# A change to a kernel

A Trainium2 kernel in Tile for eight cores. Each change is traced through the code before it is run; then its result is given, and at the end why.

## The inputs

From the reference program:

~~~python
D_MODEL = 4096
BATCH = 1
SEQ = 512
DEPTH = 1
N_MIXERS = 2
HEAD_DIM = 64
N_Q_HEADS = D_MODEL // HEAD_DIM
N_KV_HEADS = N_Q_HEADS // 8
GROUP = N_Q_HEADS // N_KV_HEADS
ATTN_INNER = N_Q_HEADS * HEAD_DIM
KV_DIM = N_KV_HEADS * HEAD_DIM
ATTN_IN_COLS = 2 * ATTN_INNER + 2 * KV_DIM
WINDOW = 128
BLOCK = 128
CONV_INNER = D_MODEL
CONV_WIDTH = 31
CONV_IN_COLS = 3 * CONV_INNER
N_ATTN_LAYERS = (DEPTH + N_MIXERS - 1) // N_MIXERS
N_CONV_LAYERS = DEPTH // N_MIXERS
EPS = 1e-5
kernel_name = "hybrid_swa_sink_conformer_conv"
_drawn_inputs = setup_float32
def setup_float32(seed: int = 0) -> dict:
    key = jax.random.key(0)
    ks = jax.random.split(key, 18)
    nrm = jax.random.normal
    NA, NC = N_ATTN_LAYERS, N_CONV_LAYERS
    return {
        "x": nrm(ks[0], (BATCH, SEQ, D_MODEL), jnp.float32),
        "norm_g": 1.0 + 0.01 * nrm(ks[1], (DEPTH, D_MODEL), jnp.float32),
        "attn_w_in": nrm(ks[2], (NA, D_MODEL, ATTN_IN_COLS), jnp.float32) * D_MODEL ** -0.5,
        "attn_b_in": 0.01 * nrm(ks[3], (NA, ATTN_IN_COLS), jnp.float32),
        "attn_sinks": 0.5 * nrm(ks[4], (NA, N_Q_HEADS), jnp.float32),
        "attn_w_out": nrm(ks[5], (NA, ATTN_INNER, D_MODEL), jnp.float32) * ATTN_INNER ** -0.5,
        "attn_b_out": 0.01 * nrm(ks[6], (NA, D_MODEL), jnp.float32),
        "conv_w_in": nrm(ks[7], (NC, D_MODEL, CONV_IN_COLS), jnp.float32) * D_MODEL ** -0.5,
        "conv_b_in": 0.01 * nrm(ks[8], (NC, CONV_IN_COLS), jnp.float32),
        "conv_dw_w": nrm(ks[9], (NC, CONV_WIDTH, CONV_INNER), jnp.float32) * CONV_WIDTH ** -0.5,
        "conv_dw_b": 0.01 * nrm(ks[10], (NC, CONV_INNER), jnp.float32),
        "conv_ln_g": 1.0 + 0.01 * nrm(ks[11], (NC, CONV_INNER), jnp.float32),
        "conv_ln_b": 0.01 * nrm(ks[12], (NC, CONV_INNER), jnp.float32),
        "conv_w_out": nrm(ks[13], (NC, CONV_INNER, D_MODEL), jnp.float32) * CONV_INNER ** -0.5,
        "conv_b_out": 0.01 * nrm(ks[14], (NC, D_MODEL), jnp.float32),
        "final_g": 1.0 + 0.01 * nrm(ks[15], (D_MODEL,), jnp.float32),
    }
def setup_float32(seed=0):
    import zlib
    import numpy as np
    out = dict(_drawn_inputs(seed))
    spreads = {}
    factors = {'norm_g': 8.0,
     'attn_b_in': 8.0,
     'attn_sinks': 64.0,
     'attn_b_out': 200.0,
     'final_g': 180.856}
    for name, (base, spread) in spreads.items():
        noise = np.random.default_rng([zlib.crc32(name.encode()), seed]).standard_normal(out[name].shape)
        drawn = base * np.exp(spread * noise) if base else spread * noise
        out[name] = __import__('jax').numpy.asarray(drawn.astype(out[name].dtype))
    for name, factor in factors.items():
        out[name] = (out[name] * factor).astype(out[name].dtype)
    return out
def setup_inputs():
    return {k: jnp.asarray(v).astype(jnp.bfloat16) for k, v in setup_float32(0).items()}
~~~

## The kernel

This version passes the check below.

~~~python
from concourse import bass, mybir
from concourse.replica_groups import PhysicalAddress, get_dma_mask_from_physical, logical_to_physical_core_id
BF = mybir.dt.bfloat16
F16 = mybir.dt.float16
F32 = mybir.dt.float32
ALU = mybir.AluOpType
ACTF = mybir.ActivationFunctionType
AX = mybir.AxisListType
PSUM = bass.MemoryType.PSUM
ALL8 = ("core_a", "core_b", "hbm")
GROUPS = [list(range(8))]
EPS = 1e-5
D = 4096
NEG = -1.0e30
XSCALE = 2.0 ** -6
def _root_route(arm):
    first = arm.logical - arm.logical % 8
    root = PhysicalAddress.from_phys(logical_to_physical_core_id(first))
    masks = [get_dma_mask_from_physical(logical_to_physical_core_id(first + r), root.phys) for r in range(8)]
    return root, masks
def input_shard_spec():
    return {
        "attn_sinks": (None, ALL8),
        "attn_w_out": (None, None, ALL8),
        "attn_b_out": (None, ALL8),
        "final_g": (ALL8,),
    }
def kernel(tc, ins, outs):
    nc = tc.nc
    x = ins["x"][0]
    w_in = ins["attn_w_in"][0]
    b_in = ins["attn_b_in"][0]
    w_out = ins["attn_w_out"][0]
    b_out = ins["attn_b_out"]
    sinks = ins["attn_sinks"]
    norm_g = ins["norm_g"]
    final_g = ins["final_g"]
    out = outs[0]
    pid_act = nc.scalar.partition_id()
    wv = w_in.rearrange("(k p) c -> p k c", p=128)
    wo = w_out.rearrange("(k p) c -> p k c", p=128)
    from contextlib import ExitStack
    with ExitStack() as es:
        const = es.enter_context(tc.sbuf_pool(name="const", bufs=1))
        big = es.enter_context(tc.sbuf_pool(name="big", bufs=1))
        wpool = es.enter_context(tc.sbuf_pool(name="wpool", bufs=16))
        sqp = es.enter_context(tc.sbuf_pool(name="sqp", bufs=1))
        xgp = es.enter_context(tc.sbuf_pool(name="xgp", bufs=1))
        kvp = es.enter_context(tc.sbuf_pool(name="kvp", bufs=1))
        small = es.enter_context(tc.sbuf_pool(name="small", bufs=4))
        work = es.enter_context(tc.sbuf_pool(name="work", bufs=2))
        accp = es.enter_context(tc.psum_pool(name="accp", bufs=5))
        sp = es.enter_context(tc.psum_pool(name="sp", bufs=2))
        ptp = es.enter_context(tc.psum_pool(name="ptp", bufs=1))
        es.enter_context(tc.manual_schedule(engines={mybir.EngineType.PE}))
        warm = const.tile([128, 512], BF, name="warm")
        nc.vector.memset(warm[:], 0.0)
        warm_ps = ptp.tile([128, 512], F32, name="pt_ps")
        for _ in range(8):
            nc.tensor.matmul(warm_ps[:], lhsT=warm[:, 0:128], rhs=warm[:], start=True, stop=True)
        xg = xgp.tile([128, 32, 512], F16, name="xg", offset=0)
        wkv = kvp.tile([128, 32, 128], BF, name="wkv", offset=0)
        def load_kv(k0, k1, eng, pid):
            eng.dma_start(wkv[:, k0:k1, 0:64], wv[:, k0:k1, bass.ds(pid * 64 + 4096, 64)])
            eng.dma_start(wkv[:, k0:k1, 64:128], wv[:, k0:k1, bass.ds(pid * 64 + 4608, 64)])
        def load_w(g, base, eng, pid, splits=((0, 4),)):
            t = wpool.tile([128, 4, 512], BF, name="w")
            for a, b in splits:
                eng.dma_start(t[:, a:b, :], wv[:, 4 * g + a:4 * g + b, bass.ds(pid * 512 + base, 512)])
            return t
        wQ = []
        load_kv(0, 4, nc.scalar, pid_act)
        wQ.append(load_w(0, 0, nc.scalar, pid_act, ((0, 1), (1, 4))))
        gT_b = const.tile([128, 1, 32], BF, name="gT_b")
        nc.sync.dma_start_transpose(gT_b[:], norm_g[0].rearrange("(k p) -> k p", p=128))
        gT = const.tile([128, 32], F32, name="gT")
        nc.vector.tensor_scalar(gT[:], gT_b[:, 0, :], XSCALE, None, ALU.mult)
        sq_acc = sqp.tile([128, 2, 512], F32, name="sq_acc", offset=0)
        kgroups = [(0, 1), (1, 2), (2, 4)] + [(4 * i, 4 * i + 4) for i in range(1, 8)]
        pid = None
        nsq = 0
        with tc.sbuf_pool(name="stage", bufs=3) as stage:
            for gi, (k0, k1) in enumerate(kgroups):
                n = k1 - k0
                xt = stage.tile([128, 4, 512], BF, name="xt")
                nc.sync.dma_start_transpose(xt[:, 0:n, :], x[:, 128 * k0:128 * k1])
                for k in range(k0, k1):
                    nc.vector.tensor_scalar(xg[:, k, :], xt[:, k - k0, :], gT[:, k:k + 1], None, ALU.mult)
                if k0 < 2:
                    nc.scalar.activation(sq_acc[:, k0:k1, :], xt[:, 0:n, :], ACTF.Square)
                else:
                    for a in range(0, n, 2):
                        sq = sqp.tile([128, 2, 512], F32, name=f"sq{nsq % 3}", offset=4096 * (1 + nsq % 3))
                        nsq += 1
                        nc.scalar.activation(sq[:], xt[:, a:a + 2, :], ACTF.Square)
                        nc.vector.tensor_tensor(sq_acc[:], sq_acc[:], sq[:], ALU.add)
                if k0 == 2:
                    pid = nc.sync.partition_id()
                    load_kv(4, 12, nc.sync, pid)
                elif k0 >= 4:
                    wQ.append(load_w(k0 // 4, 0, nc.sync, pid))
                    if k0 == 8:
                        load_kv(12, 32, nc.sync, pid)
        wZ = [load_w(g, 5120, nc.sync, pid) for g in range(8)]
        attn = es.enter_context(tc.sbuf_pool(name="attn", bufs=2))
        pid_g = nc.gpsimd.partition_id()
        bq_b = const.tile([128, 9], BF, name="bq_b")
        bias = const.tile([128, 9], F32, name="bias")
        bv = b_in.rearrange("(c p) -> p c", p=128)
        with nc.allow_non_contiguous_dma("per-partition biases"):
            nc.gpsimd.dma_start(bq_b[:, 0:4], bv[:, bass.ds(pid_g * 4, 4)])
            nc.gpsimd.dma_start(bq_b[:, 4:8], bv[:, bass.ds(pid_g * 4 + 40, 4)])
            bk = b_in.unsqueeze(1)
            nc.gpsimd.dma_start(bq_b[0:64, 8:9], bk[bass.ds(pid_g * 64 + 4096, 64), :])
            nc.gpsimd.dma_start(bq_b[64:128, 8:9], bk[bass.ds(pid_g * 64 + 4608, 64), :])
        sink_b = const.tile([128, 8], BF, name="sink_b")
        nc.gpsimd.dma_start(sink_b[:], sinks.broadcast_to([128, 8]))
        ident_f = const.tile([128, 128], F32, name="ident_f")
        nc.gpsimd.memset(ident_f[:], 0.0)
        nc.gpsimd.affine_select(out=ident_f[:], in_=ident_f[:], compare_op=ALU.not_equal, fill=1.0, base=0,
                                pattern=[[-1, 128]], channel_multiplier=1)
        ident_b = const.tile([128, 128], BF, name="ident_b")
        nc.gpsimd.tensor_copy(ident_b[:], ident_f[:])
        ones_b = const.tile([128, 128], BF, name="ones_b")
        nc.gpsimd.memset(ones_b[:], 1.0)
        eps_x = const.tile([128, 1], F32, name="eps_x")
        nc.gpsimd.memset(eps_x[:], EPS * XSCALE * XSCALE)
        eps_o = const.tile([128, 1], F32, name="eps_o")
        nc.gpsimd.memset(eps_o[:], EPS)
        mask = const.tile([128, 256], F32, name="mask")
        nc.gpsimd.memset(mask[:], 0.0)
        nc.gpsimd.affine_select(out=mask[:], in_=mask[:], compare_op=ALU.is_gt, fill=NEG, base=0,
                                pattern=[[1, 256]], channel_multiplier=-1)
        nc.gpsimd.affine_select(out=mask[:], in_=mask[:], compare_op=ALU.is_ge, fill=NEG, base=128,
                                pattern=[[-1, 256]], channel_multiplier=1)
        nc.gpsimd.tensor_copy(bias[:], bq_b[:])
        halfb = const.tile([128, 4], F32, name="halfb")
        nc.gpsimd.tensor_scalar(halfb[:], bias[:, 4:8], 0.5, None, ALU.mult)
        sink_f = const.tile([128, 8], F32, name="sink_f")
        nc.gpsimd.tensor_copy(sink_f[:], sink_b[:])
        kz = const.tile([128, 2, 512], F16, name="kz")
        nc.gpsimd.memset(kz[:], 0.0)
        vz = const.tile([128, 2, 4, 128], BF, name="vz")
        nc.gpsimd.memset(vz[:], 0.0)
        accA = [accp.tile([128, 512], F32, name="acc") for _ in range(5)]
        def mm_a(c, k):
            w = wkv[:, k, :] if c == 0 else wQ[k // 4][:, k % 4, 128 * (c - 1):128 * c]
            nc.tensor.matmul(accA[c][:], lhsT=w, rhs=xg[:, k, :], start=(k == 0), stop=(k == 31))
        KSEQ = 28
        for k in range(KSEQ):
            for c in range(5):
                mm_a(c, k)
        for k in range(KSEQ, 32):
            mm_a(0, k)
        sq1 = work.tile([128, 512], F32, name="t")
        nc.vector.tensor_tensor(sq1[:], sq_acc[:, 0, :], sq_acc[:, 1, :], ALU.add)
        sqh = work.tile([128, 512], BF, name="th")
        nc.vector.tensor_copy(sqh[:], sq1[:])
        sql = work.tile([128, 512], BF, name="th")
        nc.vector.tensor_tensor(sql[:], sq1[:], sqh[:], ALU.subtract)
        ssum_ps = ptp.tile([128, 512], F32, name="pt_ps")
        nc.tensor.matmul(ssum_ps[:], lhsT=ones_b[:], rhs=sqh[:], start=True, stop=False)
        nc.tensor.matmul(ssum_ps[:], lhsT=ones_b[:], rhs=sql[:], start=False, stop=True)
        std = work.tile([128, 512], F32, name="zb")
        nc.scalar.activation(std[:], ssum_ps[:], ACTF.Sqrt, bias=eps_x[:], scale=XSCALE * XSCALE / D)
        rstd_bc = const.tile([128, 512], F32, name="rstd_bc")
        nc.vector.reciprocal(rstd_bc[:], std[:])
        for c in range(1, 5):
            for k in range(KSEQ, 32):
                mm_a(c, k)
        qT = const.tile([128, 4, 512], F16, name="qT")
        kvT = const.tile([128, 512], BF, name="kvT")
        gate = const.tile([128, 4, 512], BF, name="gate")
        def scaled(ps):
            t = work.tile([128, 512], F32, name="t")
            nc.vector.tensor_tensor(t[:], ps[:], rstd_bc[:], ALU.mult)
            return t
        def evac_k():
            t = scaled(accA[0])
            nc.vector.tensor_scalar(kz[0:64, 0, :], t[0:64, :], bias[0:64, 8:9], None, ALU.add)
            nc.scalar.activation(kvT[:], t[:], ACTF.Identity, bias=bias[:, 8:9])
            nc.vector.tensor_copy(kz[64:128, 1, :], kz[0:64, 0, :])
        def evac_v():
            v_ps = ptp.tile([128, 4, 128], BF, name="pt_ps")
            for j in range(4):
                nc.tensor.transpose(v_ps[:, j, :], kvT[:, 128 * j:128 * j + 128], ident_b[:])
            nc.vector.tensor_copy(vz[:, 0, :, 0:64], v_ps[:, :, 64:128])
            nc.scalar.copy(vz[:, 1, :, 64:128], v_ps[:, :, 64:128])
        def evac_q(c):
            t = scaled(accA[1 + c])
            nc.scalar.activation(qT[:, c, :], t[:], ACTF.Identity, bias=bias[:, c:c + 1])
        z_ps, o_ps, att = {}, {}, {}
        def z_mm(c, k):
            if k == 0:
                z_ps[c] = accp.tile([128, 512], F32, name="acc")
            nc.tensor.matmul(z_ps[c][:], lhsT=wZ[k // 4][:, k % 4, 128 * c:128 * c + 128], rhs=xg[:, k, :],
                             start=(k == 0), stop=(k == 31))
        def z_gate(c):
            t = scaled(z_ps[c])
            th = work.tile([128, 512], BF, name="th")
            nc.scalar.activation(th[:], t[:], ACTF.Tanh, bias=halfb[:, c:c + 1], scale=0.5)
            zb = work.tile([128, 512], F32, name="zb")
            nc.gpsimd.tensor_scalar(zb[:], t[:], bias[:, 4 + c:5 + c], 0.5, ALU.add, ALU.mult)
            nc.vector.scalar_tensor_tensor(gate[:, c, :], th[:], 1.0, zb[:], ALU.add, ALU.mult)
        def scores(c, i):
            if i == 0:
                m = small.tile([128, 4, 2], F32, name="m")
                s_sb = attn.tile([128, 4, 2, 256], F32, name="s_sb")
                att[c] = m, s_sb
            m, s_sb = att[c]
            w = 128 if i == 0 else 256
            s_ps = sp.tile([128, 2, 256], F32, name="s_ps")
            nc.tensor.matmul(s_ps[:, :, 0:w], lhsT=qT[:, c, 128 * i:128 * i + 128],
                             rhs=kz[:, :, 128 * (i + 1) - w:128 * (i + 1)], start=True, stop=True)
            for h in range(2):
                nc.vector.tensor_tensor_reduce(
                    out=s_sb[:, i, h, 0:w], in0=s_ps[:, h, 0:w], in1=mask[:, 256 - w:256], scale=0.125,
                    scalar=sink_f[:, 2 * c + h:2 * c + h + 1], op0=ALU.add, op1=ALU.max, accum_out=m[:, i, h:h + 1])
        def softmax(c):
            m, s_sb = att[c]
            nm = small.tile([128, 4, 2], F32, name="nm")
            nc.vector.tensor_scalar(nm[:], m[:], -1.0, None, ALU.mult)
            es_ = small.tile([128, 4, 2], F32, name="es")
            nc.vector.tensor_tensor(es_[:], nm[:], sink_f[:, 2 * c:2 * c + 2].unsqueeze(1).broadcast_to([128, 4, 2]), ALU.add)
            nc.scalar.activation(es_[:], es_[:], ACTF.Exp)
            den = small.tile([128, 4, 2], F32, name="den")
            p = attn.tile([128, 4, 2, 256], BF, name="p")
            for h in range(2):
                for i in range(4):
                    w = 128 if i == 0 else 256
                    nc.scalar.activation(p[:, i, h, 0:w], s_sb[:, i, h, 0:w], ACTF.Exp, bias=nm[:, i, h:h + 1],
                                         accum_out=den[:, i, h:h + 1])
            rd = small.tile([128, 4, 2], F32, name="rd")
            for h in range(2):
                nc.vector.tensor_tensor(rd[:, :, h], den[:, :, h], es_[:, :, h], ALU.add)
                nc.vector.reciprocal(rd[:, :, h], rd[:, :, h])
                for i in range(4):
                    w = 128 if i == 0 else 256
                    nc.vector.tensor_scalar(p[:, i, h, 0:w], p[:, i, h, 0:w], rd[:, i, h:h + 1], None, ALU.mult)
            att[c] = p, []
        def transposed(c, h):
            p, pts = att[c]
            pt_ps = ptp.tile([128, 7, 128], BF, name="pt_ps")
            n = 0
            for i in range(4):
                for b in range(1 if i == 0 else 2):
                    nc.tensor.transpose(pt_ps[:, n, :], p[:, i, h, 128 * b:128 * b + 128], ident_b[:])
                    n += 1
            pt = attn.tile([128, 7, 128], BF, name=f"pt{h}")
            nc.scalar.copy(pt[:], pt_ps[:])
            pts.append(pt)
        def weighted(c):
            p, pts = att[c]
            o_ps[c] = accp.tile([128, 512], F32, name="acc")
            for i in range(4):
                parts = [(h, kb, 0 if i == 0 else 2 * i - 1 + (kb - i + 1)) for h in range(2)
                         for kb in range(max(i - 1, 0), i + 1)]
                for j, (h, kb, n) in enumerate(parts):
                    nc.tensor.matmul(o_ps[c][:, 128 * i:128 * i + 128], lhsT=vz[:, h, kb, :], rhs=pts[h][:, n, :],
                                     start=(j == 0), stop=(j == len(parts) - 1))
        every = [big.tile([128, 8, 1024], BF, name="every0"), sqp.tile([128, 8, 1024], BF, name="every1", offset=0)]
        mine = [big.tile([128, 1024], BF, name=f"mine{i}") for i in range(2)]
        def gated(c):
            nc.vector.tensor_tensor(mine[c // 2][:, 512 * (c % 2):512 * (c % 2) + 512], o_ps[c][:], gate[:, c, :], ALU.mult)
        def exchange(i):
            with tc.collective(replica_groups=GROUPS, shared_outs=[every[i][:]], sems=1) as cc:
                (recv,) = cc.sems
                inc = cc.remote_dma_broadcast_einops(every[i][:], mine[i][:], remote_sem=recv, repeat="R p f -> S p R f")
                cc.wait_inc(recv, inc, acquire=[every[i][:]])
        plan = {}
        def at(pos, fn, *args):
            plan.setdefault(pos, []).append((fn, args))
        evac_k()
        evac_q(0)
        at(4, evac_v)
        for c in range(4):
            base = 6 + 26 * c
            if c < 3:
                at(base, evac_q, c + 1)
            for i in range(4):
                at(base + 3 * i, scores, c, i)
            at(base + 9, softmax, c)
            at(base + 30, transposed, c, 0)
            at(base + 36, transposed, c, 1)
            at(base + 44, weighted, c)
            at(32 * c + 32, z_gate, c)
            at(base + 44, gated, c)
        at(6 + 26 + 44, exchange, 0)
        for n in range(129):
            for fn, args in plan.pop(n, ()):
                fn(*args)
            if n < 128:
                z_mm(n // 32, n % 32)
        assert not plan
        exchange(1)
        wO = []
        for r in range(8):
            t = wpool.tile([128, 4, 512], BF, name="w")
            nc.sync.dma_start(t[:], wo[:, 4 * r:4 * r + 4, :])
            wO.append(t)
        resid_b = const.tile([128, 4, 512], BF, name="resid_b")
        nc.sync.dma_start(resid_b[:], x.rearrange("(t p) c -> p t c", p=128)[:, :, bass.ds(pid * 512, 512)])
        bo_b = const.tile([128, 512], BF, name="bo_b")
        nc.sync.dma_start(bo_b[:], b_out.broadcast_to([128, 512]))
        fg_b = const.tile([128, 512], BF, name="fg_b")
        nc.sync.dma_start(fg_b[:], final_g[:].unsqueeze(0).broadcast_to([128, 512]))
        resid = kvp.tile([128, 4, 512], F32, name="resid", offset=0)
        for t in range(4):
            nc.gpsimd.tensor_tensor(resid[:, t, :], resid_b[:, t, :], bo_b[:], ALU.add)
        accO = [accp.tile([128, 512], F32, name="acc") for _ in range(4)]
        for t in range(4):
            for r in range(8):
                for j in range(2):
                    nc.tensor.matmul(accO[t][:], lhsT=every[0][:, r, 512 * j + 128 * t:512 * j + 128 * t + 128],
                                     rhs=wO[r][:, j, :], start=(r == 0 and j == 0), stop=False)
        got = [xgp.tile([128, 8, 257], F32, name=f"got{t}", offset=t * 8224) for t in range(4)]
        for t in range(4):
            nc.gpsimd.memset(got[t][:], 0.0)
        es.enter_context(tc.manual_schedule(engines={mybir.EngineType.DVE, mybir.EngineType.Activation}))
        cc = es.enter_context(tc.collective(replica_groups=GROUPS, shared_outs=[g[:] for g in got], sems=4))
        def produce(t):
            for r in range(8):
                for j in range(2):
                    nc.tensor.matmul(accO[t][:], lhsT=every[1][:, r, 512 * j + 128 * t:512 * j + 128 * t + 128],
                                     rhs=wO[r][:, 2 + j, :], start=False, stop=(r == 7 and j == 1))
            res = work.tile([128, 512], F32, name="t")
            nc.vector.tensor_tensor(res[:], accO[t][:], resid[:, t, :], ALU.add)
            send = work.tile([128, 512], F32, name="zb")[:, 0:257]
            sqo = work.tile([128, 512], BF, name="th")
            nc.scalar.activation(sqo[:], res[:], ACTF.Square, accum_out=send[:, 256:257])
            nc.vector.tensor_tensor(send[:, 0:256].bitcast(BF), res[:], fg_b[:], ALU.mult)
            for arm in tc.SwitchCoreId([mybir.EngineType.Pool], n=128):
                root, masks = _root_route(arm)
                rank = arm.logical % 8
                cc.remote_dma(got[t][:, rank, :], send, remote_sem=cc.sems[t], pid=root.pnc, routing_id=root.rid,
                              dma_engine_mask=masks[rank])
                if rank == 0:
                    cc.wait_inc(cc.sems[t], sum(m.bit_count() for m in masks), acquire=[got[t][:]])
        def normalise(t):
            ss = small.tile([128, 1], F32, name="ss")
            nc.vector.tensor_reduce(ss[:], got[t][:, :, 256:257].rearrange("p r o -> p (r o)"), AX.X, ALU.add)
            sd = small.tile([128, 1], F32, name="sd")
            nc.scalar.activation(sd[:], ss[:], ACTF.Sqrt, bias=eps_o[:], scale=1.0 / D)
            rs = small.tile([128, 1], F32, name="rs")
            nc.vector.reciprocal(rs[:], sd[:])
            gb = got[t][:].bitcast(BF)
            nc.vector.tensor_scalar(gb[:, 0:6, 0:512], gb[:, 0:6, 0:512], rs[:], None, ALU.mult)
            nc.scalar.activation(gb[:, 6:8, 0:512], gb[:, 6:8, 0:512], ACTF.Copy, scale=rs[:])
            nc.sync.dma_start(out[0, 128 * t:128 * t + 128, :].rearrange("p (r c) -> p r c", r=8), gb[:, :, 0:512])
        for t in range(4):
            produce(t)
            if t > 0:
                normalise(t - 1)
        normalise(3)
~~~

## The check

Each version is built for the chip and then run in the instruction-level simulator with its race detector on. The run must end, and the outputs must be finite and agree with the reference within bounds. A version can fail by a data race, a semaphore race, a deadlock, NaN or inf, wrong values, a read of memory that it has not written, or a refusal by the build. The simulator fills memory that was never written with NaN and refuses most reads of bytes that still belong to an earlier tile. Tile gives a tile its slot at its first write; tiles of one tag take their slots in the order in which the code first writes them, while other ready work may be reordered; a deadlock over slots is found when the kernel is built.

## Change 1, to the kernel above

~~~diff
--- before.py
+++ after.py
@@ -63,27 +63,30 @@
         def load_kv(k0, k1, eng, pid):
             eng.dma_start(wkv[:, k0:k1, 0:64], wv[:, k0:k1, bass.ds(pid * 64 + 4096, 64)])
             eng.dma_start(wkv[:, k0:k1, 64:128], wv[:, k0:k1, bass.ds(pid * 64 + 4608, 64)])
-        def load_w(g, base, eng, pid, splits=((0, 4),)):
-            t = wpool.tile([128, 4, 512], BF, name="w")
-            for a, b in splits:
-                eng.dma_start(t[:, a:b, :], wv[:, 4 * g + a:4 * g + b, bass.ds(pid * 512 + base, 512)])
-            return t
-        wQ = []
+        wQ = [None] * 8
+        def new_w():
+            return wpool.tile([128, 4, 512], BF, name="w")
+        def load_w(t, g, base, eng, pid, a=0, b=4):
+            eng.dma_start(t[:, a:b, :], wv[:, 4 * g + a:4 * g + b, bass.ds(pid * 512 + base, 512)])
+        wQ[0], wQ[1] = new_w(), new_w()
+        load_w(wQ[0], 0, 0, nc.scalar, pid_act, 0, 1)
         load_kv(0, 4, nc.scalar, pid_act)
-        wQ.append(load_w(0, 0, nc.scalar, pid_act, ((0, 1), (1, 4))))
+        load_w(wQ[0], 0, 0, nc.scalar, pid_act, 1, 4)
+        load_kv(4, 12, nc.scalar, pid_act)
+        load_w(wQ[1], 1, 0, nc.scalar, pid_act)
         gT_b = const.tile([128, 1, 32], BF, name="gT_b")
-        nc.sync.dma_start_transpose(gT_b[:], norm_g[0].rearrange("(k p) -> k p", p=128))
         gT = const.tile([128, 32], F32, name="gT")
-        nc.vector.tensor_scalar(gT[:], gT_b[:, 0, :], XSCALE, None, ALU.mult)
         sq_acc = sqp.tile([128, 2, 512], F32, name="sq_acc", offset=0)
-        kgroups = [(0, 1), (1, 2), (2, 4)] + [(4 * i, 4 * i + 4) for i in range(1, 8)]
         pid = None
         nsq = 0
-        with tc.sbuf_pool(name="stage", bufs=3) as stage:
-            for gi, (k0, k1) in enumerate(kgroups):
+        with tc.sbuf_pool(name="stage", bufs=4) as stage:
+            for k0, k1 in [(0, 1), (1, 2), (2, 4)] + [(4 * i, 4 * i + 4) for i in range(1, 8)]:
                 n = k1 - k0
                 xt = stage.tile([128, 4, 512], BF, name="xt")
                 nc.sync.dma_start_transpose(xt[:, 0:n, :], x[:, 128 * k0:128 * k1])
+                if k0 == 0:
+                    nc.sync.dma_start_transpose(gT_b[:], norm_g[0].rearrange("(k p) -> k p", p=128))
+                    nc.vector.tensor_scalar(gT[:], gT_b[:, 0, :], XSCALE, None, ALU.mult)
                 for k in range(k0, k1):
                     nc.vector.tensor_scalar(xg[:, k, :], xt[:, k - k0, :], gT[:, k:k + 1], None, ALU.mult)
                 if k0 < 2:
@@ -94,14 +97,24 @@
                         nsq += 1
                         nc.scalar.activation(sq[:], xt[:, a:a + 2, :], ACTF.Square)
                         nc.vector.tensor_tensor(sq_acc[:], sq_acc[:], sq[:], ALU.add)
-                if k0 == 2:
+                if k0 == 4:
                     pid = nc.sync.partition_id()
-                    load_kv(4, 12, nc.sync, pid)
-                elif k0 >= 4:
-                    wQ.append(load_w(k0 // 4, 0, nc.sync, pid))
-                    if k0 == 8:
-                        load_kv(12, 32, nc.sync, pid)
-        wZ = [load_w(g, 5120, nc.sync, pid) for g in range(8)]
+                if k0 == 12:
+                    load_kv(12, 20, nc.sync, pid)
+                if k0 == 24:
+                    load_kv(20, 32, nc.sync, pid)
+                if k0 >= 8:
+                    g = k0 // 4 if k0 < 24 else 0
+                    if g:
+                        wQ[g] = new_w()
+                        load_w(wQ[g], g, 0, nc.sync, pid)
+        for g in (6, 7):
+            wQ[g] = new_w()
+            load_w(wQ[g], g, 0, nc.sync, pid)
+        wZ = []
+        for g in range(8):
+            wZ.append(new_w())
+            load_w(wZ[g], g, 5120, nc.sync, pid)
         attn = es.enter_context(tc.sbuf_pool(name="attn", bufs=2))
         pid_g = nc.gpsimd.partition_id()
         bq_b = const.tile([128, 9], BF, name="bq_b")
@@ -121,6 +134,7 @@
                                 pattern=[[-1, 128]], channel_multiplier=1)
         ident_b = const.tile([128, 128], BF, name="ident_b")
         nc.gpsimd.tensor_copy(ident_b[:], ident_f[:])
+        tiny = const.tile([128, 1], F32, name="tiny")
         ones_b = const.tile([128, 128], BF, name="ones_b")
         nc.gpsimd.memset(ones_b[:], 1.0)
         eps_x = const.tile([128, 1], F32, name="eps_x")
@@ -146,12 +160,11 @@
         def mm_a(c, k):
             w = wkv[:, k, :] if c == 0 else wQ[k // 4][:, k % 4, 128 * (c - 1):128 * c]
             nc.tensor.matmul(accA[c][:], lhsT=w, rhs=xg[:, k, :], start=(k == 0), stop=(k == 31))
-        KSEQ = 28
-        for k in range(KSEQ):
+        KSUM, KSEQ = 26, 28
+        for k in range(KSUM):
             for c in range(5):
                 mm_a(c, k)
-        for k in range(KSEQ, 32):
-            mm_a(0, k)
+        nc.scalar.activation(tiny[:], eps_x[:], ACTF.Sqrt)
         sq1 = work.tile([128, 512], F32, name="t")
         nc.vector.tensor_tensor(sq1[:], sq_acc[:, 0, :], sq_acc[:, 1, :], ALU.add)
         sqh = work.tile([128, 512], BF, name="th")
@@ -165,7 +178,10 @@
         nc.scalar.activation(std[:], ssum_ps[:], ACTF.Sqrt, bias=eps_x[:], scale=XSCALE * XSCALE / D)
         rstd_bc = const.tile([128, 512], F32, name="rstd_bc")
         nc.vector.reciprocal(rstd_bc[:], std[:])
-        for c in range(1, 5):
+        for k in range(KSUM, KSEQ):
+            for c in range(5):
+                mm_a(c, k)
+        for c in range(5):
             for k in range(KSEQ, 32):
                 mm_a(c, k)
         qT = const.tile([128, 4, 512], F16, name="qT")
@@ -274,18 +290,18 @@
         evac_q(0)
         at(4, evac_v)
         for c in range(4):
-            base = 6 + 26 * c
+            base = 2 + 26 * c
             if c < 3:
                 at(base, evac_q, c + 1)
             for i in range(4):
                 at(base + 3 * i, scores, c, i)
             at(base + 9, softmax, c)
-            at(base + 30, transposed, c, 0)
-            at(base + 36, transposed, c, 1)
-            at(base + 44, weighted, c)
+            at(base + 32, transposed, c, 0)
+            at(base + 38, transposed, c, 1)
+            at(base + 46, weighted, c)
             at(32 * c + 32, z_gate, c)
-            at(base + 44, gated, c)
-        at(6 + 26 + 44, exchange, 0)
+            at(max(base + 46, 32 * c + 32), gated, c)
+        at(2 + 26 + 46, exchange, 0)
         for n in range(129):
             for fn, args in plan.pop(n, ()):
                 fn(*args)
@@ -315,9 +331,11 @@
                                      rhs=wO[r][:, j, :], start=(r == 0 and j == 0), stop=False)
         got = [xgp.tile([128, 8, 257], F32, name=f"got{t}", offset=t * 8224) for t in range(4)]
         for t in range(4):
-            nc.gpsimd.memset(got[t][:], 0.0)
+            nc.gpsimd.memset(got[t][:, 1:8, :], 0.0)
         es.enter_context(tc.manual_schedule(engines={mybir.EngineType.DVE, mybir.EngineType.Activation}))
+        nc.scalar.activation(tiny[:], eps_o[:], ACTF.Sqrt)
         cc = es.enter_context(tc.collective(replica_groups=GROUPS, shared_outs=[g[:] for g in got], sems=4))
+        cc.wait_entry_barrier(synchronizes=[])
         def produce(t):
             for r in range(8):
                 for j in range(2):
@@ -325,17 +343,18 @@
                                      rhs=wO[r][:, 2 + j, :], start=False, stop=(r == 7 and j == 1))
             res = work.tile([128, 512], F32, name="t")
             nc.vector.tensor_tensor(res[:], accO[t][:], resid[:, t, :], ALU.add)
-            send = work.tile([128, 512], F32, name="zb")[:, 0:257]
+            send = got[t][:, 0, :]
             sqo = work.tile([128, 512], BF, name="th")
             nc.scalar.activation(sqo[:], res[:], ACTF.Square, accum_out=send[:, 256:257])
             nc.vector.tensor_tensor(send[:, 0:256].bitcast(BF), res[:], fg_b[:], ALU.mult)
             for arm in tc.SwitchCoreId([mybir.EngineType.Pool], n=128):
                 root, masks = _root_route(arm)
                 rank = arm.logical % 8
-                cc.remote_dma(got[t][:, rank, :], send, remote_sem=cc.sems[t], pid=root.pnc, routing_id=root.rid,
-                              dma_engine_mask=masks[rank])
                 if rank == 0:
-                    cc.wait_inc(cc.sems[t], sum(m.bit_count() for m in masks), acquire=[got[t][:]])
+                    cc.wait_inc(cc.sems[t], sum(m.bit_count() for m in masks[1:]), acquire=[got[t][:, 1:8, :]])
+                else:
+                    cc.remote_dma(got[t][:, rank, :], send, remote_sem=cc.sems[t], pid=root.pnc,
+                                  routing_id=root.rid, dma_engine_mask=masks[rank])
         def normalise(t):
             ss = small.tile([128, 1], F32, name="ss")
             nc.vector.tensor_reduce(ss[:], got[t][:, :, 256:257].rearrange("p r o -> p (r o)"), AX.X, ALU.add)
@@ -344,9 +363,14 @@
             rs = small.tile([128, 1], F32, name="rs")
             nc.vector.reciprocal(rs[:], sd[:])
             gb = got[t][:].bitcast(BF)
-            nc.vector.tensor_scalar(gb[:, 0:6, 0:512], gb[:, 0:6, 0:512], rs[:], None, ALU.mult)
+            rows = out[0, 128 * t:128 * t + 128, :].rearrange("p (r c) -> p r c", r=8)
+            for a, b in ((0, 3), (3, 6)):
+                nc.vector.tensor_scalar(gb[:, a:b, 0:512], gb[:, a:b, 0:512], rs[:], None, ALU.mult)
             nc.scalar.activation(gb[:, 6:8, 0:512], gb[:, 6:8, 0:512], ACTF.Copy, scale=rs[:])
-            nc.sync.dma_start(out[0, 128 * t:128 * t + 128, :].rearrange("p (r c) -> p r c", r=8), gb[:, :, 0:512])
+            for arm in tc.SwitchCoreId([mybir.EngineType.SP], n=128):
+                if arm.logical % 8 == 0:
+                    for a, b in ((0, 3), (3, 8)):
+                        nc.sync.dma_start(rows[:, a:b, :], gb[:, a:b, 0:512])
         for t in range(4):
             produce(t)
             if t > 0:
~~~

### Trace

1. Hunks in order.
 - Weight loads: `load_w` now fills a given tile; `new_w()` makes tag `w` tiles (16 slots); the scalar queue also carries `wkv` k 4..12 and `wQ[1]`.
 - `gT_b` transpose moves after the first x transpose; stage `bufs` goes 3 to 4.
 - Sync loads of `wkv`, `wQ[2..7]` and `wZ` are rearranged.
 - New `tiny` [128,1] F32, target of two extra Sqrt activations.
 - Sum-of-squares matmuls move from after k=27 (and c=0) to after k=25.
 - Plan positions change (`base`, +32, +38, +46, `max`, exchange at 74).
 - Tail: memset of `got` rows 1..7 only; `cc.wait_entry_barrier(synchronizes=[])`; `send` becomes `got[t][:, 0, :]`; rank 0 no longer sends; waits use `masks[1:]`.
 - Output: two DVE pieces, and DMAs issued only in the root's SP arm.

2. Weight coverage. `wQ[0]` gets 0..1 and 1..4, `wQ[1]` all four. In the loop k0=8 gives g=2, 12 gives 3, 16 gives 4, 20 gives 5; 24 and 28 give g=0, which `if g:` skips. The loop `for g in (6, 7)` fills the rest. No entry stays None. `wkv` is written over 0..4, 4..12, 12..20 and 20..32: all 32. Tag `w` first writes are wQ0..7 then wZ0..7, 16 tiles on 16 slots, and wO afterwards takes released wQ slots. `pid` is made at k0=4 and first used at k0=8.

3. Is `gT` read before it is written? At k0=0 the transpose of `norm_g` and the `tensor_scalar` into `gT` stand before `for k in range(k0, k1)`. Both transposes are on sync, so no second transposing stream appears; the scalar queue carries plain copies. Closed.

4. Space. Stage is 4 x 4096 = 16384 B, closed before `attn` opens. `attn` is 2 x (8192 + 4096 + 1792 + 1792) = 31744 B, so stage is not the peak. The peak, counted with 32-byte padding: const 25024 before `tiny`, big 20480, wpool 65536, sqp 16384, xgp 32896, kvp 8192, small 1024, work 10240, attn 31744: 211520. With `tiny` 211552, against about 208 KiB, the usable size the Trainium skill's SBUF page gives. About 1,200 B remain. PSUM stays 5 + 2 + 1 banks.

5. `tiny`: written by `nc.scalar.activation(tiny[:], eps_x[:], ACTF.Sqrt)`; `eps_x` is memset earlier on gpsimd, `eps_o` likewise. Nothing reads `tiny`. Two writes from ACT to the same tile are tracked. Legal F32 SBUF operands.

6. The moved sum. The PE order is now k 0..25 for all c, then the two `ssum_ps` matmuls, then k 26, 27, then c 0..4 for k 28..31. Each accA chain still has k=0 first and k=31 last, each in its own bank, so `ssum_ps` with `start=True` in the `pt_ps` bank clears no chain's bits. Could PE waiting on `sqh` hold back what `sqh` needs? `sq_acc` needs x, the stage slots, ACT and DVE. The stage slots are released by DVE and ACT reads, and the w loads need no release. Nothing there depends on PE past the warm-up. `ssum_ps` needs the `warm_ps` bank, whose matmuls stand earlier. No cycle.

7. Plan by hand, base = 2, 28, 54, 80. c=0: evac_q(1) and scores at 2, scores 5, 8, 11, softmax 11, transposed 34 and 40, weighted 48, z_gate 32, gated max(48,32)=48. c=1: weighted 74, z_gate 64, gated 74. c=2: 100, 96, 100. c=3: weighted 126, z_gate 128, gated max(126,128)=128. Without the max, `gated(3)` would stand before its gate; with it, z_gate(3) is appended first at 128. `range(129)` reaches 128, so `assert not plan` holds.

8. An earlier-freed slot for each `acc` tile in write order: accA0..4, z0 (n=0, after `evac_k` frees accA0), z1 at 32 (accA1, freed by evac_q(0)), o0 at 48 (accA2, evac_q(1) at 2), z2 at 64 (accA3, evac_q(2) at 28), o1 at 74 (accA4, evac_q(3) at 54), z3 at 96 (z0, z_gate(0) at 32), o2 at 100 (z1 at 64 or o0 at 48), o3 at 126 (z2, z_gate(2) at 96, or o1). Every releaser stands earlier in code. The four accO come after 128. `p` third use at 63 needs p of c=0, finished by transposed at 40; `pt0` third use at 86 needs weighted(0) at 48; `s_sb` third at 54 needs softmax at 11. No slot deadlock.

9. exchange(0) is at 74, the position of gated(1). It is appended after the c loop, so it follows `gated(1)` in that list; mine[0] is complete. exchange(1) follows the loop and so gated(3).

10. `got` rows. Does every row hold written bytes when `normalise` reads it? Row 0: columns 0..255 from `send[:, 0:256].bitcast(BF)`, 512 bf16 values, and column 256 from `accum_out=send[:, 256:257]`, on every core. Rows 1..7: memset everywhere, then remote writes on the root. The reduce over column 256 is therefore finite on all cores; non-roots see their own sum plus zeros, above zero. No NaN.

11. Semaphore count. Ranks 1..7 each send with `masks[rank]`; the root waits for the sum over `masks[1:]`, seven masks. The dropped self-send leaves both sides together. Own semaphore per t, so no sharing between steps.

12. Root acquire covers `got[t][:, 1:8, :]`; row 0 comes from local DVE and ACT writes, tracked as tile accesses. Remote rows 1..7 and local row 0 are disjoint bytes: row stride 1028 B, no overlap. On a non-root, can `normalise` scale row 0 in place while the remote DMA still reads it? It is a write after a read of the same tile, tracked; the former `zb` send buffer with two slots relied on the same tracking at t=2. Send columns are complete before the DMA, since `send` is its source.

13. Entry barrier. Rows 1..7 of the root must be memset before peers write. The collective lists all of `got` as `shared_outs`, opened after the memsets in code. Does `synchronizes=[]` loosen the senders' wait? The call adds a wait outside the switch, on every core, which rank 0 needs now that it has no remote DMA of its own. What the empty list covers is not shown in the printed lines; if it frees `remote_dma` from the wait, a race with the root's memset or its xg reads becomes possible. Against that, each sender's data depends on exchange(1), which needs the root's `mine[1]`, after the root's last z_mm. That orders xg reads in practice, though not the Pool memset formally. Deadlock: the memsets that readiness needs follow the release of xg, on every core alike. No cycle.

14. Output. Before, non-roots wrote all-zero rows to `out`, since their `got` was only memset, and the check passed; so only the root's output can be compared. Now non-roots write nothing. The root writes rows 0..3 and 3..8, all eight, after DVE 0..3, 3..6 and ACT 6..8. Each DMA is plain, issued from SP, with gb tracked.

15. Weighing. Plan, slots, chains, counts and space close. The riskiest access is peers writing `got` rows 1..7 on the root, closed by `shared_outs=[g[:] for g in got]` together with the barrier wait; the remaining doubt is the meaning of `synchronizes=[]`, where B would be the failure. The forecast is a pass.

Verdict before the run: it passes the check (chance of passing: 77 in 100).

### Result

The version passed the check.

## Why change 1 passed

A near version read memory that it had not written, or went out of bounds:

~~~text
concourse.bass_interp.WorkerFailure: Worker process crashed during simulation: 5 (exit code 1), 6 (exit code 1)
Worker 5 raised RuntimeError: Attempt to read data for sbuf tensor gate_520 (id: 74) accessed memory that's uninitialized
(The other workers' errors are in this exception's `raised`, and on stderr.)
~~~

From that version to this one:

~~~diff
--- before.py
+++ after.py
@@ -301,5 +301,5 @@
             at(base + 46, weighted, c)
             at(32 * c + 32, z_gate, c)
-            at(base + 46, gated, c)
+            at(max(base + 46, 32 * c + 32), gated, c)
         at(2 + 26 + 46, exchange, 0)
         for n in range(129):
~~~

The likeliest break was `gated(3)`. The change puts `weighted` at base + 46 with base = 2 + 26c: 48, 74, 100, 126. `z_gate(c)` stands at 32c + 32: 32, 64, 96, 128. For c = 3 the gate would come two positions after `weighted`. `gated` reads `gate[:, c, :]`, which only the `scalar_tensor_tensor` in `z_gate` writes. Tile takes dependencies from the order of the code, so a read traced before its write gets no wait on it.

The line `at(max(base + 46, 32 * c + 32), gated, c)` puts `gated(3)` at 128. `z_gate(3)` is appended to that list first, so the gate is written before it is read.

The near version has `at(base + 46, gated, c)`. Only c = 3 differs: `gated(3)` runs at 126 and reads `gate[:, 3, :]` while nothing has written it. Its message names that tile: `gate_520 ... accessed memory that's uninitialized`. In the kernel before the change, `gated(3)` stood at 6 + 78 + 44 = 128, after `z_gate(3)` in the same list.

The new row 0 of `got` also holds: each core writes its columns 0 to 256 before use, and rows 1..7 are memset.

On a chip. No chip run of this version is shown, and a pass in the simulator leaves that open.

The trace in hindsight. The forecast was right. Step 7 decided it: "Without the max, `gated(3)` would stand before its gate", which the near version's run confirms. Steps 10 and 11 close the new row 0 and the seven-mask count. Step 13 leaves `synchronizes=[]` open and leans on practical order; the result settles that no race was reported, for the simulator only. Step 4's total recounts to 211552 bytes, about 1,200 under the usable size.

To carry over. When a schedule table of positions is shifted, recompute for every index, the last included, that each reader's position follows its writer's, and at equal positions check the order of appending.
